# A change to a kernel

A Trainium2 kernel in Tile. Each change is traced through the code before it is run; then its result is given, and at the end why.

## The inputs

From the reference program:

~~~python
D_MODEL = 1024
BATCH = 1
SEQ = 512
DEPTH = 1
HEAD_DIM = 64
SB_HEADS = 8
DIL_PAIRS = ((128, 1), (512, 4), (2048, 16))
DIL_HEADS_PER_GROUP = 4
DIL_HEADS = DIL_HEADS_PER_GROUP * len(DIL_PAIRS)
SB_WIDTH = SB_HEADS * HEAD_DIM
DIL_WIDTH = DIL_HEADS * HEAD_DIM
DIL_OUT_WIDTH = DIL_HEADS_PER_GROUP * HEAD_DIM
IN_WIDTH = 3 * SB_WIDTH + 3 * DIL_WIDTH + 2 * D_MODEL
D_FF = ((8 * D_MODEL + 3 * 256 - 1) // (3 * 256)) * 256
Q_BLOCK = 128
RMS_EPS = 1e-6
ALIBI_MAX_BIAS = 8.0
SPLITS = tuple(int(c) for c in np.cumsum([SB_WIDTH, SB_WIDTH, SB_WIDTH, DIL_WIDTH, DIL_WIDTH, DIL_WIDTH, D_MODEL]))
kernel_name = "hybrid_stickbreak_dilated_gated"
_drawn_inputs = setup_inputs
def setup_inputs(seed: int = 0) -> dict:
    key = jax.random.key(seed)
    ks = jax.random.split(key, 11)
    f32 = jnp.float32
    def nrm(k, shape, fan_in):
        return jax.random.normal(k, shape, f32) * (fan_in ** -0.5)
    return {
        "x": jax.random.normal(ks[0], (BATCH, SEQ, D_MODEL), f32),
        "norm_mix_g": 1.0 + 0.01 * jax.random.normal(ks[1], (DEPTH, D_MODEL), f32),
        "w_in": nrm(ks[2], (DEPTH, D_MODEL, IN_WIDTH), D_MODEL),
        "w_sb_up": nrm(ks[3], (DEPTH, SB_WIDTH, D_MODEL), SB_WIDTH),
        "w_dil_up": nrm(ks[4], (DEPTH, DIL_OUT_WIDTH, D_MODEL), DIL_OUT_WIDTH),
        "w_out": nrm(ks[5], (DEPTH, D_MODEL, D_MODEL), D_MODEL),
        "norm_ffn_g": 1.0 + 0.01 * jax.random.normal(ks[6], (DEPTH, D_MODEL), f32),
        "w_ffn_in": nrm(ks[7], (DEPTH, D_MODEL, 2 * D_FF), D_MODEL),
        "w_ffn_out": nrm(ks[8], (DEPTH, D_FF, D_MODEL), D_FF),
        "norm_final_g": 1.0 + 0.01 * jax.random.normal(ks[9], (D_MODEL,), f32),
    }
def setup_inputs(seed=0):
    import zlib
    import numpy as np
    out = dict(_drawn_inputs(seed))
    spreads = {}
    factors = {'norm_mix_g': 8.0, 'norm_ffn_g': 7.821, 'norm_final_g': 5.701}
    for name, (base, spread) in spreads.items():
        noise = np.random.default_rng([zlib.crc32(name.encode()), seed]).standard_normal(out[name].shape)
        drawn = base * np.exp(spread * noise) if base else spread * noise
        out[name] = __import__('jax').numpy.asarray(drawn.astype(out[name].dtype))
    for name, factor in factors.items():
        out[name] = (out[name] * factor).astype(out[name].dtype)
    return out
~~~

## The kernel

This version passes the check below.

~~~python
import math
from contextlib import ExitStack, nullcontext
import concourse.bass as bass
import concourse.bass_isa as bass_isa
import concourse.tile as tile
from concourse import mybir
from concourse._compat import with_exitstack
from concourse.masks import make_identity
F32 = mybir.dt.float32
F32R = mybir.dt.float32r
BF16 = mybir.dt.bfloat16
AF = mybir.ActivationFunctionType
ALU = mybir.AluOpType
P = 128
S = 512
D = 1024
KD = D // P
DFF = 2816
KF = DFF // P
EPS = 1e-6
NEG = -(2.0 ** 100)
NOSYNC = mybir.DependencyInfo(mybir.DependencyClass.NoSync, mybir.DependencyReason.SCHED_ONLY)
BANKS = {"proj": 2, "att": 5, "o": 1}
RAW, NT, NR, NQ, NS = 3, 10, 9, 16, 10
@with_exitstack
def trunk_kernel(ctx, tc, xT, gains, w_in, w_up, w_o, w_f, w_d, bias, out):
    nc = tc.nc
    V, A, G, T = nc.vector, nc.scalar, nc.gpsimd, nc.tensor
    cp = ctx.enter_context(tc.tile_pool(name="cp", bufs=1))
    wp = ctx.enter_context(tc.tile_pool(name="wp", bufs=3))
    xp = ctx.enter_context(tc.tile_pool(name="xp", bufs=1))
    pp = ctx.enter_context(tc.tile_pool(name="pp", bufs=2, space=bass.MemoryType.PSUM))
    def bank(tag, name):
        return pp.tile([P, S], F32, tag=tag, name=name, bufs=BANKS[tag])
    warm = cp.tile([P, P], BF16)
    V.memset(warm, 0.0)
    pw = bank("o", "warm")
    for _ in range(9):
        T.matmul(pw, warm, warm.unsqueeze(1).to_broadcast([P, 4, P]), start=True, stop=True)
    A.preload_act_table_set("natural_log_exp_and_others")
    chunks = []
    def add_chunks(ap, n, per):
        for i in range(n):
            chunks.append((ap[i], per))
    add_chunks(w_in, 46, 1024)
    add_chunks(w_up, 8, 768)
    add_chunks(w_o, 8, 1024)
    add_chunks(w_f, 44, 1024)
    for f in range(KD):
        for o, n in ((0, 1024), (1024, 1024), (2048, 768)):
            chunks.append((w_d[f][:, o:o + n], n))
    raws, parts = {}, {}
    state = {"dma": 0, "split": 0}
    def dma_chunk(i):
        ap, n = chunks[i]
        r = wp.tile([P, 1024], F32, tag="raw", name=f"raw{i}", bufs=RAW)
        nc.sync.dma_start(out=r[:, :n], in_=ap)
        raws[i] = r
    def split_chunk(i):
        n = chunks[i][1]
        r = raws.pop(i)
        hi = wp.tile([P, 1024], F32R, tag="whi", name=f"whi{i}")
        lo = wp.tile([P, 1024], F32R, tag="wlo", name=f"wlo{i}")
        A.copy(hi[:, :n], r[:, :n])
        V.tensor_tensor(out=lo[:, :n], in0=r[:, :n], in1=hi[:, :n].bitcast(F32), op=ALU.subtract)
        parts[i] = (hi, lo)
    def weights(i, ahead=2):
        with tc.high_priority() if i > 4 else nullcontext():
            while state["split"] <= min(i + ahead, len(chunks) - 1):
                j = state["split"]
                while state["dma"] <= min(j + 2, len(chunks) - 1):
                    dma_chunk(state["dma"])
                    state["dma"] += 1
                split_chunk(j)
                state["split"] += 1
        return parts[i]
    def mm3(ps, shi, slo, mhi, mlo, first, last):
        T.matmul(ps, shi, mhi, start=first, stop=False)
        T.matmul(ps, shi, mlo, start=False, stop=False)
        T.matmul(ps, slo, mhi, start=False, stop=last)
    def split_to(hi, lo, src):
        A.copy(hi, src)
        V.tensor_tensor(out=lo, in0=src, in1=hi.bitcast(F32), op=ALU.subtract)
    xs, xh, xl = [], [], []
    sqp = ctx.enter_context(tc.tile_pool(name="sqp", bufs=2))
    gt = cp.tile([P, 24], F32)
    nc.gpsimd.dma_start(out=gt, in_=gains)
    def norm_split(k, x, gcol, hi, lo):
        g = gt[:, gcol + k:gcol + k + 1]
        i = A.mul(hi, x, g)
        V.scalar_tensor_tensor(out=lo, in0=x, scalar=g, in1=hi.bitcast(F32), op0=ALU.mult, op1=ALU.subtract)
        return i
    def norm_square(k, x, acc, name, after=None):
        sq = acc if k == 0 else sqp.tile([P, S], F32, tag="sq", name=f"sq{name}_{k}")
        i = A.activation(sq, x, AF.Square)
        if after is not None:
            tc.add_manual_dep(i.ins, after.ins.name, NOSYNC, reason="issue order")
        if k:
            G.tensor_tensor(out=acc, in0=acc, in1=sq, op=ALU.add)
    attp = tc.tile_pool(name="attp", bufs=1)
    ap_ = attp.__enter__()
    acc1 = cp.tile([P, S], F32, tag="acc", name="acc1")
    for i in range(2):
        raws[i] = wp.tile([P, 1024], F32, tag="raw", name=f"raw{i}", bufs=RAW)
        parts[i] = tuple(wp.tile([P, 1024], F32R, tag=f"w{t}", name=f"w{t}{i}") for t in ("hi", "lo"))
    state.update(dma=2, split=2)
    for k in range(KD):
        if k % 2 == 0:
            cs = slice(k * P, (k + 2) * P)
            for i in range(2):
                nc.sync.dma_start(out=raws[i][:, cs], in_=w_in[i][:, cs])
                if i == 0:
                    x = ap_.tile([P, S], F32, tag="t", name=f"x{k}", bufs=NT)
                    nc.sync.dma_start(out=x, in_=xT[k])
                    xs.append(x)
        else:
            x = ap_.tile([P, S], F32, tag="t", name=f"x{k}", bufs=NT)
            nc.sync.dma_start(out=x, in_=xT[k])
            xs.append(x)
    for k in range(KD):
        cs = slice(k * P, (k + 2) * P)
        if k % 2 == 0:
            split_to(parts[0][0][:, cs], parts[0][1][:, cs], raws[0][:, cs])
        hi = xp.tile([P, S], F32R, tag=f"xh{k}", name=f"xh{k}")
        lo = xp.tile([P, S], F32R, tag=f"xl{k}", name=f"xl{k}")
        last_split = norm_split(k, xs[k], 0, hi, lo)
        if k % 2 == 0:
            split_to(parts[1][0][:, cs], parts[1][1][:, cs], raws[1][:, cs])
        xh.append(hi)
        xl.append(lo)
    for k in range(KD):
        norm_square(k, xs[k], acc1, "1", last_split)
    ident = cp.tile([P, P], F32)
    make_identity(nc, ident)
    idb = cp.tile([P, P], BF16)
    V.tensor_copy(idb, ident)
    ones = cp.tile([P, P], F32)
    G.memset(ones, 1.0)
    mh = cp.tile([P, 8], F32)
    G.memset(mh, -0.5)
    tri0 = ap_.tile([P, S], F32, tag="t", name="tri0", bufs=NT)[:, :P]
    G.memset(tri0, -1.0)
    G.affine_select(out=tri0, in_=tri0, pattern=[[-1, P]], compare_op=ALU.is_ge, fill=0.0, base=0, channel_multiplier=1)
    tri = cp.tile([P, P], F32R)
    V.tensor_copy(tri, tri0)
    mask0 = ap_.tile([P, S], F32, tag="t", name="mask0", bufs=NT)[:, :2 * P].rearrange("p (a b) -> p a b", a=2)
    G.memset(mask0, NEG)
    G.affine_select(out=mask0, in_=mask0, pattern=[[0, 2], [-1, P]], compare_op=ALU.is_ge, fill=0.0, base=0, channel_multiplier=1)
    mask = cp.tile([P, 2, P], BF16)
    V.tensor_copy(mask, mask0)
    def blk(t, kind, c):
        if kind == 0:
            return t[:, c * P:(c + 1) * P]
        return t.rearrange("p (i c) -> p c i", c=4)[:, c, :]
    def row_factors(acc, sq, n, name):
        ps = bank("o" if name in "12" else "att", f"ss{name}")
        for t in (acc, sq):
            for j in range(n if t is not None else 0):
                T.matmul(ps[:, j:j + 1], blk(t, j // 4, j % 4), ones[:, 0:1], start=t is acc and j == 0,
                         stop=t is sq or sq is None, skip_group_check=True)
        ms = cp.tile([P, 8], F32, tag="ms", name=f"ms{name}")
        i = V.tensor_scalar(out=ms[:, :n], in0=ps[:, :n], scalar1=1.0 / D, scalar2=EPS, op0=ALU.mult, op1=ALU.add)
        r = cp.tile([P, 8], F32, tag="r", name=f"r{name}")
        G.tensor_tensor(out=r[:, :n], in0=ms[:, :n], in1=mh[:, :n], op=ALU.pow)
        return r, i
    def broadcast_rows(r, c0, n, name):
        dg = sqp.tile([P, S], F32, tag="sq", name=f"dg{name}")
        for c in range(n):
            d = dg[:, c * P:(c + 1) * P]
            if c % 2:
                A.mul(d, ident, r[:, c:c + 1])
            else:
                V.tensor_scalar_mul(d, ident, r[:, c:c + 1])
        ps = bank("o" if name in "12" else "att", f"rb{name}")
        T.matmul(ps[:, :n * P], ones, dg[:, :n * P], start=True, stop=True)
        return ps
    with tc.high_priority():
        r1, _ = row_factors(acc1, None, 8, "1")
        rbp = broadcast_rows(r1, 0, 4, "1")
        rb = cp.tile([P, S], F32, tag="rb", name="rb1")
        V.tensor_copy(rb, rbp)
    ci = [0]
    def next_weights(ahead=2):
        w = weights(ci[0], ahead)
        ci[0] += 1
        return w
    def product(ps, mh_, ml_, w, nk, first=True, last=True, k0=0):
        hi, lo = w
        for k in range(nk):
            cs = slice(k * P, (k + 1) * P)
            mm3(ps, hi[:, cs], lo[:, cs], mh_[k0 + k], ml_[k0 + k], first and k == 0, last and k == nk - 1)
    def proj_feature(name, scale=None, ps=None):
        if ps is None:
            ps = bank("proj", f"pj{name}")
            product(ps, xh, xl, next_weights(), KD)
        o = ap_.tile([P, S], F32, tag="qk", name=name, bufs=NQ)
        with tc.high_priority():
            if scale is None:
                V.tensor_tensor(out=o, in0=ps, in1=rb, op=ALU.mult)
            else:
                V.scalar_tensor_tensor(out=o, in0=ps, scalar=scale, in1=rb, op0=ALU.mult, op1=ALU.mult)
        return o
    def proj_token(name, kind, wide):
        v = ap_.tile([P, 4, wide], F32, tag=name, name=name)
        nk = 1024 // wide
        if wide == 512:
            banks = [bank("att", f"pv{name}{c}") for c in range(4)]
            order = [(j, c) for j in range(KD // nk) for c in range(4)]
            w = {}
        else:
            w = {0: next_weights(), 1: next_weights(1)}
            order = [(j, c) for c in range(4) for j in range(KD // nk)]
            banks = {}
        for j, c in order:
            if j not in w:
                w[j] = next_weights()
            if c not in banks if wide != 512 else False:
                banks[c] = bank("proj", f"pv{name}{c}")
            ps = banks[c][:, :wide]
            whi, wlo = w[j]
            for i in range(nk):
                k = j * nk + i
                cs = slice(i * wide, (i + 1) * wide)
                mm3(ps, blk(xh[k], kind, c), blk(xl[k], kind, c), whi[:, cs], wlo[:, cs], k == 0, k == KD - 1)
            if j == KD // nk - 1:
                with tc.high_priority():
                    A.mul(v[:, c, :], ps, r1[:, 4 * kind + c:4 * kind + c + 1])
        return v
    def tt(name):
        return ap_.tile([P, S], F32, tag="t", name=name, bufs=NT)
    def rt(name):
        return ap_.tile([P, S], F32R, tag="rr", name=name, bufs=NR)
    def stack(name):
        return ap_.tile([P, S], F32R, tag="st", name=name, bufs=NS)
    o_hi, o_lo = [], []
    def split_out(name, src):
        if name[0] == "s":
            hi = ap_.tile([P, S], F32R, tag=f"oh{name}", name=f"oh{name}")
            lo = ap_.tile([P, S], F32R, tag=f"ol{name}", name=f"ol{name}")
        else:
            hi, lo = stack(f"oh{name}"), stack(f"ol{name}")
        split_to(hi, lo, src)
        o_hi.append(hi)
        o_lo.append(lo)
    def sb_pair(n, q, k, v, hb):
        hs = [slice(0, 64), slice(64, 128)]
        ks, qa, qb = [], [], []
        for h in range(2):
            ks.append(stack(f"ks{n}{h}"))
            qa.append(stack(f"qa{n}{h}"))
            qb.append(stack(f"qb{n}{h}"))
            A.copy(ks[h][hs[0]], k[hs[h]])
            V.tensor_tensor(out=ks[h][hs[1]], in0=k[hs[h]], in1=ks[h][hs[0]].bitcast(F32), op=ALU.subtract)
            for r in hs:
                A.copy(qa[h][r], q[hs[h]])
                V.tensor_tensor(out=qb[h][r], in0=q[hs[h]], in1=qa[h][r].bitcast(F32), op=ALU.subtract)
        def score(ps, o, h, a, start):
            ps = ps[:, o:o + S - a * P]
            if a < 3:
                T.matmul(ps, ks[h][:, a * P:(a + 1) * P], qa[h][:, a * P:], start=start, stop=False, skip_group_check=True)
                T.matmul(ps, ks[h][:, a * P:(a + 1) * P], qb[h][:, a * P:], start=False, stop=False, skip_group_check=True)
            else:
                T.matmul(ps, k[hs[h], a * P:], q[hs[h], a * P:], start=start, stop=False, skip_group_check=True)
        def scores(name, parts, masked):
            ps = bank("att", f"z{n}{name}")
            for i, (h, a, o) in enumerate(parts):
                score(ps, o, h, a, i == 0)
            T.matmul(ps.rearrange("p (a b) -> p a b", b=P)[:, masked, :], idb, mask[:, :len(parts)], start=False, stop=False, skip_group_check=True)
            return ps
        def breaks(name, ps):
            t = tt(f"t{n}{name}")
            A.activation(t, ps, AF.Abs)
            A.activation(t, t, AF.Exp, scale=-1.0)
            A.activation(t, t, AF.Ln, bias=1.0)
            V.scalar_tensor_tensor(out=t, in0=ps, scalar=0.0, in1=t, op0=ALU.max, op1=ALU.add)
            hi, lo = rt(f"h{n}{name}"), rt(f"l{n}{name}")
            split_to(hi, lo, t)
            T.matmul(ps, tri, hi, start=False, stop=False, skip_group_check=True)
            T.matmul(ps, tri, lo, start=False, stop=True, skip_group_check=True)
            return ps, t
        def total(name, t):
            r = tt(f"r{n}{name}")
            G.partition_all_reduce(r, t, P, bass_isa.ReduceOp.add)
            return r
        def later(ps, t, cs, r):
            V.tensor_tensor(out=t[:, cs], in0=ps[:, cs], in1=r, op=ALU.subtract)
            A.activation(t[:, cs], t[:, cs], AF.Exp)
        def plain(ps, t, cols):
            v = lambda y: y.rearrange("p (a b) -> p a b", b=P)[:, cols, :]
            A.activation(v(t), v(ps), AF.Exp)
        z13 = [scores(f"x{h}", [(h, 1, 0), (h, 3, 384)], slice(0, 4, 3)) for h in range(2)]
        z2 = scores("y", [(0, 2, 0), (1, 2, 256)], slice(0, 4, 2))
        b13 = [breaks(f"x{h}", z13[h]) for h in range(2)]
        b2 = breaks("y", z2)
        r13 = [total(f"x{h}", b13[h][1]) for h in range(2)]
        r2 = total("y", b2[1])
        plain(*b2, slice(0, 4, 2))
        for h in range(2):
            o = 256 * h
            later(*b2, slice(o + 128, o + 256), r13[h][:, 384:512])
            G.tensor_tensor(out=r2[:, o + 128:o + 256], in0=r2[:, o + 128:o + 256], in1=r13[h][:, 384:512], op=ALU.add)
            plain(*b13[h], slice(0, 4, 3))
            later(*b13[h], slice(128, 384), r2[:, o:o + 256])
            G.tensor_tensor(out=r13[h][:, 128:384], in0=r13[h][:, 128:384], in1=r2[:, o:o + 256], op=ALU.add)
        z0 = [scores(f"z{h}", [(h, 0, 0)], slice(0, 1)) for h in range(2)]
        b0 = [breaks(f"z{h}", z0[h]) for h in range(2)]
        for h in range(2):
            plain(*b0[h], slice(0, 1))
            later(*b0[h], slice(128, 512), r13[h][:, 0:384])
        po = bank("o", f"o{n}")
        for a in range(4):
            for h in range(2):
                if a == 0:
                    m = b0[h][1]
                elif a == 1:
                    m = b13[h][1][:, 0:384]
                elif a == 2:
                    m = b2[1][:, 256 * h:256 * h + 256]
                else:
                    m = b13[h][1][:, 384:512]
                c = (hb + h) * 64
                T.matmul(po[hs[h], a * P:], v[:, a, c:c + 64], m, start=a == 0, stop=a == 3, skip_group_check=True)
        split_out(f"s{n}", po)
    def dil_pair(n, q, k, v):
        hs = [slice(0, 64), slice(64, 128)]
        ptiles = []
        for h in range(2):
            sl = 2 * n + h
            pr, tl = [], []
            for g in range(3):
                ps = bank("att", f"d{n}{h}{g}")
                for c in range(4):
                    T.matmul(blk(ps, g, c), blk(k[g][hs[h]], g, c), blk(q[g][hs[h]], g, c), start=True, stop=True)
                pr.append(ps)
            ps = bank("att", f"d{n}{h}3")
            for c in range(3):
                T.matmul(ps[:, (c + 1) * P:(c + 2) * P], blk(k[0][hs[h]], 0, c), blk(q[0][hs[h]], 0, c + 1), start=True, stop=True)
            pr.append(ps)
            for g in range(4):
                t = tt(f"p{n}{h}{g}")
                b = bt[:, sl, g, :]
                if g == 0:
                    vt = lambda y: y.rearrange("p (c i) -> p c i", c=4)
                    bb = b.unsqueeze(1).to_broadcast([P, 4, P])
                elif g < 3:
                    vt = lambda y: y.rearrange("p (i c) -> p i c", c=4)
                    bb = b.unsqueeze(2).to_broadcast([P, P, 4])
                else:
                    vt = lambda y: y[:, P:].rearrange("p (c i) -> p c i", c=3)
                    bb = b.unsqueeze(1).to_broadcast([P, 3, P])
                V.tensor_tensor(out=vt(t), in0=vt(pr[g]), in1=bb, op=ALU.add)
                tl.append(t)
            m = tt(f"m{n}{h}")
            V.tensor_tensor(out=m, in0=tl[0], in1=tl[1], op=ALU.max)
            V.tensor_tensor(out=m, in0=m, in1=tl[2], op=ALU.max)
            V.tensor_tensor(out=m[:, P:], in0=m[:, P:], in1=tl[3][:, P:], op=ALU.max)
            mb = tt(f"mb{n}{h}")
            G.partition_all_reduce(mb, m, P, bass_isa.ReduceOp.max)
            for g in range(4):
                s = slice(P if g == 3 else 0, S)
                V.tensor_tensor(out=tl[g][:, s], in0=tl[g][:, s], in1=mb[:, s], op=ALU.subtract)
                A.activation(tl[g][:, s], tl[g][:, s], AF.Exp)
            G.tensor_tensor(out=m, in0=tl[0], in1=tl[1], op=ALU.add)
            G.tensor_tensor(out=m, in0=m, in1=tl[2], op=ALU.add)
            G.tensor_tensor(out=m[:, P:], in0=m[:, P:], in1=tl[3][:, P:], op=ALU.add)
            ptiles.append((tl, m))
        pn = bank("o", f"n{n}")
        for g in range(3):
            for c in range(4):
                for h in range(2):
                    cl = (2 * n + h) * 64
                    T.matmul(blk(pn[hs[h]], g, c), v[g][:, c, cl:cl + 64], blk(ptiles[h][0][g], g, c),
                             start=g == 0 and c == 0, stop=False, skip_group_check=True)
        for c in range(3):
            for h in range(2):
                cl = (2 * n + h) * 64
                T.matmul(pn[hs[h], (c + 1) * P:(c + 2) * P], v[0][:, c, cl:cl + 64], ptiles[h][0][3][:, (c + 1) * P:(c + 2) * P],
                         start=False, stop=c == 2, skip_group_check=True)
        pl = bank("att", f"dl{n}")
        for h in range(2):
            T.matmul(pl[hs[h]], ones[:, :64], ptiles[h][1], start=True, stop=True)
        rl = tt(f"rl{n}")
        V.reciprocal(rl, pl)
        V.tensor_tensor(out=rl, in0=pn, in1=rl, op=ALU.mult)
        split_out(f"d{n}", rl)
    vs = None
    for n in range(4):
        first = [None, None]
        if n == 0:
            first = [bank("proj", f"first{i}") for i in range(2)]
            w = [next_weights(1 - i) for i in range(2)]
            for j in range(KD):
                for i in range(2):
                    cs = slice(j * P, (j + 1) * P)
                    mm3(first[i], w[i][0][:, cs], w[i][1][:, cs], xh[j], xl[j], j == 0, j == KD - 1)
        q = proj_feature(f"sq{n}", 0.125, first[0])
        k = proj_feature(f"sk{n}", None, first[1])
        if n == 0:
            vs = proj_token("vs", 0, 512)
        sb_pair(n, q, k, vs, 2 * n)
    bt = ap_.tile([P, 4, 512], F32, tag="vs", name="bt").rearrange("p a (b c) -> p a b c", b=4)
    nc.gpsimd.dma_start(out=bt.rearrange("p a b c -> p (a b c)"), in_=bias)
    qd, kd, vd = [], [], []
    for g in range(3):
        qd.append([proj_feature(f"dq{g}{i}", 0.125) for i in range(2)])
        kd.append([proj_feature(f"dk{g}{i}") for i in range(2)])
        if g == 0:
            vd.append(proj_token("vd0", 0, 256))
    v12 = proj_token("vd12", 1, 512)
    vd += [v12[:, :, 0:256], v12[:, :, 256:512]]
    for n in range(2):
        dil_pair(n, [t[n] for t in qd], [t[n] for t in kd], vd)
    gs, gd = [], []
    for f in range(KD):
        gs.append(proj_feature(f"gs{f}"))
        gd.append(proj_feature(f"gd{f}"))
    mhi, mlo = [], []
    for f in range(KD):
        whi, wlo = next_weights()
        p1 = bank("att", f"us{f}")
        product(p1, o_hi, o_lo, (whi, wlo), 4)
        p2 = bank("att", f"ud{f}")
        product(p2, o_hi, o_lo, (whi[:, 512:], wlo[:, 512:]), 2, k0=4)
        A.activation(gs[f], gs[f], AF.Sigmoid)
        A.activation(gd[f], gd[f], AF.Sigmoid)
        V.tensor_tensor(out=gs[f], in0=p1, in1=gs[f], op=ALU.mult)
        V.tensor_tensor(out=gd[f], in0=p2, in1=gd[f], op=ALU.mult)
        V.tensor_tensor(out=gs[f], in0=gs[f], in1=gd[f], op=ALU.add)
        hi = xp.tile([P, S], F32R, tag=f"xh{f}", name=f"mh{f}")
        lo = xp.tile([P, S], F32R, tag=f"xl{f}", name=f"ml{f}")
        split_to(hi, lo, gs[f])
        mhi.append(hi)
        mlo.append(lo)
    attp.__exit__(None, None, None)
    fp = ctx.enter_context(tc.tile_pool(name="fp", bufs=1))
    x2, uh, ul = [], [], []
    acc2 = cp.tile([P, S], F32, tag="acc", name="acc2")
    xall = fp.tile([P, KD, S], F32)
    for f in range(KD):
        x = xall[:, f, :]
        nc.gpsimd.dma_start(out=x, in_=xT[f])
        ps = bank("proj", f"po{f}")
        product(ps, mhi, mlo, next_weights(), KD)
        V.tensor_tensor(out=x, in0=ps, in1=x, op=ALU.add)
        hi = fp.tile([P, S], F32R, tag=f"uh{f}", name=f"uh{f}")
        lo = fp.tile([P, S], F32R, tag=f"ul{f}", name=f"ul{f}")
        norm_split(f, x, 8, hi, lo)
        norm_square(f, x, acc2, "2")
        x2.append(x)
        uh.append(hi)
        ul.append(lo)
    with tc.high_priority():
        r2, _ = row_factors(acc2, None, 4, "2")
        rbp2 = broadcast_rows(r2, 0, 4, "2")
        rb2 = cp.tile([P, S], F32, tag="rb", name="rb2")
        V.tensor_copy(rb2, rbp2)
    hh, hl = [], []
    for i in range(KF):
        pg = bank("att", f"pg{i}")
        product(pg, uh, ul, next_weights(), KD)
        pu = bank("att", f"pu{i}")
        product(pu, uh, ul, next_weights(), KD)
        a = fp.tile([P, S], F32, tag="fa", name=f"fa{i}", bufs=2)
        b = fp.tile([P, S], F32, tag="fb", name=f"fb{i}", bufs=2)
        V.tensor_tensor(out=a, in0=pg, in1=rb2, op=ALU.mult)
        A.activation(a, a, AF.Silu)
        V.tensor_tensor(out=b, in0=pu, in1=rb2, op=ALU.mult)
        V.tensor_tensor(out=a, in0=a, in1=b, op=ALU.mult)
        if i < KD:
            hi = xp.tile([P, S], F32R, tag=f"xh{i}", name=f"hh{i}")
            lo = xp.tile([P, S], F32R, tag=f"xl{i}", name=f"hl{i}")
        else:
            hi = fp.tile([P, S], F32R, tag=f"hh{i}", name=f"hh{i}")
            lo = fp.tile([P, S], F32R, tag=f"hl{i}", name=f"hl{i}")
        split_to(hi, lo, a)
        hh.append(hi)
        hl.append(lo)
    acc3 = cp.tile([P, S], F32, tag="acc", name="acc3")
    def finish_block(f, ps, cs):
        x = x2[f][:, cs]
        added = V.tensor_tensor(out=x, in0=ps[:, cs], in1=x, op=ALU.add)
        if f < KD - 1:
            sq = acc3 if f == 0 else sqp.tile([P, S], F32, tag="sq", name=f"sq3_{f}")
            A.activation(sq, x, AF.Square)
            if f:
                G.tensor_tensor(out=acc3, in0=acc3, in1=sq, op=ALU.add)
        else:
            A.activation(lsq[:, cs], x, AF.Square)
        A.mul(x, x, gt[:, 16 + f:17 + f])
        return added
    for f in range(KD - 1):
        ps = bank("proj", f"pd{f}")
        for j, nk in ((0, 8), (8, 8), (16, 6)):
            product(ps, hh, hl, next_weights(), nk, j == 0, j == 16, k0=j)
        finish_block(f, ps, slice(0, S))
    ws = [next_weights(2 - j) for j in range(3)]
    lsq = sqp.tile([P, S], F32, tag="sq", name="lsq")
    hs = S // 2
    def scale_rows(cs, rb3, rs3, parts, after=()):
        for i, (eng, f, n) in enumerate(parts):
            y = xall[:, f:f + n, cs]
            if eng is G:
                for j in range(n):
                    G.tensor_tensor(out=y[:, j], in0=y[:, j], in1=rs3, op=ALU.mult)
                continue
            op = V.tensor_tensor(out=y, in0=y, in1=rb3[:, :hs].unsqueeze(1).to_broadcast([P, n, hs]), op=ALU.mult)
            if after:
                tc.add_manual_dep(op.ins, after[min(i // 2, len(after) - 1)].ins.name, NOSYNC, reason="issue order")
        for _, f, n in parts:
            nc.sync.dma_start(out=out[f:f + n, :, cs].rearrange("f p t -> p f t"), in_=xall[:, f:f + n, cs])
    pending = None
    for half in range(2):
        cs = slice(half * hs, (half + 1) * hs)
        ps = bank("proj", f"pd7{half}")
        for w, j, nk in zip(ws, (0, 8, 16), (8, 8, 6)):
            product(ps[:, cs], [t[:, cs] for t in hh], [t[:, cs] for t in hl], w, nk, j == 0, j == 16, k0=j)
        added = finish_block(KD - 1, ps, cs)
        if half:
            pw = bank("proj", "warm2")
            for _ in range(4):
                T.matmul(pw, warm, warm.unsqueeze(1).to_broadcast([P, 4, P]), start=True, stop=True)
        r3, ms3 = row_factors(acc3[:, cs], lsq[:, cs], 2, f"3{half}")
        rb3 = broadcast_rows(r3, 0, 2, f"3{half}")
        rs3 = sqp.tile([P, S], F32, tag="sq", name=f"rs3{half}")[:, :hs]
        A.copy(rs3, rb3[:, :hs])
        if half:
            scale_rows(*pending, [(V, 0, 2), (V, 2, 2), (V, 4, 2), (G, 6, 2)], after=(added, ms3))
            scale_rows(cs, rb3, rs3, [(V, 0, 1), (V, 1, 2), (V, 3, 2), (G, 6, 2), (V, 5, 1)])
        pending = (cs, rb3, rs3)
def _layout(inputs, np):
    def feature(w, cols):
        k = w.shape[0] // P
        return w[:, cols].reshape(k, P, P).transpose(1, 0, 2).reshape(P, k * P)
    def token(w, wide):
        n = D * wide // (P * 1024)
        return list(w.reshape(n, D // (P * n), P, wide).transpose(0, 2, 1, 3).reshape(n, P, 1024))
    def fb(c0, i):
        return slice(c0 + i * P, c0 + (i + 1) * P)
    w = inputs["w_in"][0]
    ch = []
    for n in range(4):
        ch.append(feature(w, fb(0, n)))
        ch.append(feature(w, fb(512, n)))
        if n == 0:
            ch += token(w[:, 1024:1536], 512)
    for g in range(3):
        ch += [feature(w, fb(1536, 2 * g + i)) for i in range(2)]
        ch += [feature(w, fb(2304, 2 * g + i)) for i in range(2)]
        if g == 0:
            ch += token(w[:, 3072:3328], 256)
    ch += token(w[:, 3328:3840], 512)
    for f in range(KD):
        ch.append(feature(w, fb(3840, f)))
        ch.append(feature(w, fb(4864, f)))
    wf, wd = inputs["w_ffn_in"][0], inputs["w_ffn_out"][0]
    fch = []
    for i in range(KF):
        fch.append(feature(wf, fb(0, i)))
        fch.append(feature(wf, fb(DFF, i)))
    up = [np.concatenate([feature(inputs["w_sb_up"][0], fb(0, f)), feature(inputs["w_dil_up"][0], fb(0, f))], axis=1) for f in range(KD)]
    gains = [inputs[n].reshape(KD, P).transpose(1, 0) for n in ("norm_mix_g", "norm_ffn_g", "norm_final_g")]
    return {
        "in_xT_dram": inputs["x"][0].transpose(1, 0).reshape(KD, P, S),
        "in_gains_dram": np.concatenate(gains, axis=1),
        "in_w_in_dram": np.stack(ch),
        "in_w_up_dram": np.stack(up),
        "in_w_out_dram": np.stack([feature(inputs["w_out"][0], fb(0, f)) for f in range(KD)]),
        "in_w_ffn_in_dram": np.stack(fch),
        "in_w_ffn_out_dram": np.stack([feature(wd, fb(0, f)) for f in range(KD)]),
    }
def _alibi(np):
    slopes = np.exp2(-8.0 * np.arange(1, 13, dtype=np.float32) / np.float32(12)).astype(np.float32)
    kk, qq = np.arange(P)[:, None], np.arange(P)[None, :]
    t = np.zeros((P, 4, 4, P), np.float32)
    for h in range(4):
        same = (kk % 4) == (qq % 4)
        cases = [
            (slopes[h], qq - kk, qq >= kk, 1),
            (slopes[4 + h], qq - kk, qq >= kk, 4),
            (slopes[8 + h], qq // 4 - kk // 4, same & (qq >= kk), 16),
            (slopes[h], P + qq - kk, kk >= qq, 1),
        ]
        for g, (sl, dist, ok, dil) in enumerate(cases):
            t[:, h, g, :] = np.where(ok, -(sl * (dist * dil).astype(np.float32)), np.float32(-1e30))
    return t.reshape(P, 16 * P)
def kernel(**inputs):
    import numpy as np
    import concourse.bacc as bacc
    from concourse.bass_utils import run_bass_kernel_spmd
    inputs = {n: np.asarray(a) for n, a in inputs.items()}
    arrays = {n: np.ascontiguousarray(a) for n, a in _layout(inputs, np).items()}
    arrays["in_bias_dram"] = _alibi(np)
    nc = bacc.Bacc("TRN2", target_bir_lowering=False, num_devices=1)
    args = [nc.dram_tensor(n, a.shape, mybir.dt.from_np(a.dtype), kind="ExternalInput").ap() for n, a in arrays.items()]
    args.append(nc.dram_tensor("out_0_dram", (KD, P, S), F32, kind="ExternalOutput").ap())
    with tile.TileContext(nc, schedule_with_timeline_sim=True) as tc:
        trunk_kernel(tc, *args)
    r = run_bass_kernel_spmd(nc, [arrays], core_ids=[0])
    got = r.results[0]["out_0_dram"]
    return np.ascontiguousarray(got.reshape(D, S).transpose(1, 0)).reshape(1, S, D)
~~~

## The check

Each version is built for the chip and then run in the instruction-level simulator with its race detector on. The run must end, and the outputs must be finite and agree with the reference within bounds. A version can fail by a data race, a semaphore race, a deadlock, NaN or inf, wrong values, a read of memory that it has not written, or a refusal by the build. The simulator fills memory that was never written with NaN and refuses most reads of bytes that still belong to an earlier tile. Tile gives a tile its slot at its first write; tiles of one tag take their slots in the order in which the code first writes them, while other ready work may be reordered; a deadlock over slots is found when the kernel is built.

## Change 1, to the kernel above

~~~diff
--- before.py
+++ after.py
@@ -21,7 +21,7 @@
 NEG = -(2.0 ** 100)
 NOSYNC = mybir.DependencyInfo(mybir.DependencyClass.NoSync, mybir.DependencyReason.SCHED_ONLY)
 BANKS = {"proj": 2, "att": 5, "o": 1}
-RAW, NT, NR, NQ, NS = 3, 10, 9, 16, 10
+RAW, NT, NR, NQ, NS = 3, 12, 12, 16, 4
 @with_exitstack
 def trunk_kernel(ctx, tc, xT, gains, w_in, w_up, w_o, w_f, w_d, bias, out):
     nc = tc.nc
@@ -143,6 +143,8 @@
     G.affine_select(out=tri0, in_=tri0, pattern=[[-1, P]], compare_op=ALU.is_ge, fill=0.0, base=0, channel_multiplier=1)
     tri = cp.tile([P, P], F32R)
     V.tensor_copy(tri, tri0)
+    less = cp.tile([P, P], F32R)
+    V.tensor_scalar_mul(less, ones, -1.0)
     mask0 = ap_.tile([P, S], F32, tag="t", name="mask0", bufs=NT)[:, :2 * P].rearrange("p (a b) -> p a b", a=2)
     G.memset(mask0, NEG)
     G.affine_select(out=mask0, in_=mask0, pattern=[[0, 2], [-1, P]], compare_op=ALU.is_ge, fill=0.0, base=0, channel_multiplier=1)
@@ -244,29 +246,16 @@
         o_lo.append(lo)
     def sb_pair(n, q, k, v, hb):
         hs = [slice(0, 64), slice(64, 128)]
-        ks, qa, qb = [], [], []
-        for h in range(2):
-            ks.append(stack(f"ks{n}{h}"))
-            qa.append(stack(f"qa{n}{h}"))
-            qb.append(stack(f"qb{n}{h}"))
-            A.copy(ks[h][hs[0]], k[hs[h]])
-            V.tensor_tensor(out=ks[h][hs[1]], in0=k[hs[h]], in1=ks[h][hs[0]].bitcast(F32), op=ALU.subtract)
-            for r in hs:
-                A.copy(qa[h][r], q[hs[h]])
-                V.tensor_tensor(out=qb[h][r], in0=q[hs[h]], in1=qa[h][r].bitcast(F32), op=ALU.subtract)
-        def score(ps, o, h, a, start):
-            ps = ps[:, o:o + S - a * P]
-            if a < 3:
-                T.matmul(ps, ks[h][:, a * P:(a + 1) * P], qa[h][:, a * P:], start=start, stop=False, skip_group_check=True)
-                T.matmul(ps, ks[h][:, a * P:(a + 1) * P], qb[h][:, a * P:], start=False, stop=False, skip_group_check=True)
-            else:
-                T.matmul(ps, k[hs[h], a * P:], q[hs[h], a * P:], start=start, stop=False, skip_group_check=True)
-        def scores(name, parts, masked):
-            ps = bank("att", f"z{n}{name}")
-            for i, (h, a, o) in enumerate(parts):
-                score(ps, o, h, a, i == 0)
-            T.matmul(ps.rearrange("p (a b) -> p a b", b=P)[:, masked, :], idb, mask[:, :len(parts)], start=False, stop=False, skip_group_check=True)
-            return ps
+        zx = [bank("att", f"zx{n}{h}") for h in range(2)]
+        zy = bank("att", f"zy{n}")
+        def place(h, a):
+            if a == 2:
+                return zy[:, 256 * h:256 * h + 256]
+            return zx[h][:, 0:384] if a == 1 else zx[h][:, 384:512]
+        def score(ps, h, a, start):
+            T.matmul(ps, k[hs[h], a * P:(a + 1) * P], q[hs[h], a * P:], start=start, stop=False, skip_group_check=True)
+        def masked(ps, blocks, m):
+            T.matmul(ps.rearrange("p (a b) -> p a b", b=P)[:, blocks, :], idb, mask[:, :m], start=False, stop=False, skip_group_check=True)
         def breaks(name, ps):
             t = tt(f"t{n}{name}")
             A.activation(t, ps, AF.Abs)
@@ -275,51 +264,55 @@
             V.scalar_tensor_tensor(out=t, in0=ps, scalar=0.0, in1=t, op0=ALU.max, op1=ALU.add)
             hi, lo = rt(f"h{n}{name}"), rt(f"l{n}{name}")
             split_to(hi, lo, t)
-            T.matmul(ps, tri, hi, start=False, stop=False, skip_group_check=True)
-            T.matmul(ps, tri, lo, start=False, stop=True, skip_group_check=True)
-            return ps, t
-        def total(name, t):
-            r = tt(f"r{n}{name}")
-            G.partition_all_reduce(r, t, P, bass_isa.ReduceOp.add)
-            return r
-        def later(ps, t, cs, r):
-            V.tensor_tensor(out=t[:, cs], in0=ps[:, cs], in1=r, op=ALU.subtract)
-            A.activation(t[:, cs], t[:, cs], AF.Exp)
-        def plain(ps, t, cols):
-            v = lambda y: y.rearrange("p (a b) -> p a b", b=P)[:, cols, :]
-            A.activation(v(t), v(ps), AF.Exp)
-        z13 = [scores(f"x{h}", [(h, 1, 0), (h, 3, 384)], slice(0, 4, 3)) for h in range(2)]
-        z2 = scores("y", [(0, 2, 0), (1, 2, 256)], slice(0, 4, 2))
-        b13 = [breaks(f"x{h}", z13[h]) for h in range(2)]
-        b2 = breaks("y", z2)
-        r13 = [total(f"x{h}", b13[h][1]) for h in range(2)]
-        r2 = total("y", b2[1])
-        plain(*b2, slice(0, 4, 2))
+            return t, (hi, lo)
+        def take(ps, w, parts, cs, last=False):
+            for i, t in enumerate(parts):
+                T.matmul(ps, w, t[:, cs], start=False, stop=last and i == 1, skip_group_check=True)
+        for h, a, start in ((0, 2, True), (1, 1, True), (0, 1, True), (1, 3, False), (0, 3, False)):
+            score(place(h, a), h, a, start)
+        for h in range(2):
+            masked(zx[h], slice(0, 4, 3), 2)
+        zz = [bank("att", f"zz{n}{h}") for h in range(2)]
+        score(zy[:, 256:], 1, 2, False)
+        for h in range(2):
+            score(zz[h], h, 0, True)
+        masked(zy, slice(0, 4, 2), 2)
+        for h in range(2):
+            masked(zz[h], slice(0, 1), 1)
+        bx = [breaks(f"x{h}", zx[h]) for h in range(2)]
+        by = breaks("y", zy)
+        bz = [breaks(f"z{h}", zz[h]) for h in range(2)]
+        full = slice(0, S)
+        for h in range(2):
+            take(zx[h], tri, bx[h][1], full)
+        take(zy, tri, by[1], full)
         for h in range(2):
             o = 256 * h
-            later(*b2, slice(o + 128, o + 256), r13[h][:, 384:512])
-            G.tensor_tensor(out=r2[:, o + 128:o + 256], in0=r2[:, o + 128:o + 256], in1=r13[h][:, 384:512], op=ALU.add)
-            plain(*b13[h], slice(0, 4, 3))
-            later(*b13[h], slice(128, 384), r2[:, o:o + 256])
-            G.tensor_tensor(out=r13[h][:, 128:384], in0=r13[h][:, 128:384], in1=r2[:, o:o + 256], op=ALU.add)
-        z0 = [scores(f"z{h}", [(h, 0, 0)], slice(0, 1)) for h in range(2)]
-        b0 = [breaks(f"z{h}", z0[h]) for h in range(2)]
-        for h in range(2):
-            plain(*b0[h], slice(0, 1))
-            later(*b0[h], slice(128, 512), r13[h][:, 0:384])
+            take(zy[:, o + 128:o + 256], less, bx[h][1], slice(384, 512), h == 1)
+            take(zx[h][:, 256:384], less, bx[h][1], slice(384, 512))
+            take(zx[h][:, 128:384], less, by[1], slice(o, o + 256), True)
+        A.activation(by[0], zy, AF.Exp)
+        for h in range(2):
+            A.activation(bx[h][0], zx[h], AF.Exp)
+        for h in range(2):
+            take(zz[h], tri, bz[h][1], full)
+            take(zz[h][:, 128:512], less, bx[h][1], slice(0, 384))
+            take(zz[h][:, 256:512], less, by[1], slice(256 * h, 256 * h + 256))
+            take(zz[h][:, 384:512], less, bx[h][1], slice(384, 512), True)
+            A.activation(bz[h][0], zz[h], AF.Exp)
         po = bank("o", f"o{n}")
-        for a in range(4):
+        for a in (3, 2, 1, 0):
             for h in range(2):
                 if a == 0:
-                    m = b0[h][1]
+                    m = bz[h][0]
                 elif a == 1:
-                    m = b13[h][1][:, 0:384]
+                    m = bx[h][0][:, 0:384]
                 elif a == 2:
-                    m = b2[1][:, 256 * h:256 * h + 256]
+                    m = by[0][:, 256 * h:256 * h + 256]
                 else:
-                    m = b13[h][1][:, 384:512]
+                    m = bx[h][0][:, 384:512]
                 c = (hb + h) * 64
-                T.matmul(po[hs[h], a * P:], v[:, a, c:c + 64], m, start=a == 0, stop=a == 3, skip_group_check=True)
+                T.matmul(po[hs[h], a * P:], v[:, a, c:c + 64], m, start=a == 3, stop=a == 0, skip_group_check=True)
         split_out(f"s{n}", po)
     def dil_pair(n, q, k, v):
         hs = [slice(0, 64), slice(64, 128)]
~~~

### Trace

1. Hunks in order.
 - Constants: tag `t` 10→12, `rr` 9→12, `st` 10→4; `qk` stays at 16.
 - `less`: a new [128,128] F32R tile in `cp`, equal to `ones` times -1.
 - `sb_pair` scores: the stacked `ks/qa/qb` split goes. Direct F32 matmuls with K=64 go into `zx[0]`, `zx[1]`, `zy`, `zz[0]`, `zz[1]`, all of tag `att` (5 banks).
 - `breaks` returns `t, (hi, lo)`. `total`, `later`, `plain` go; `take` replaces them with matmuls against `tri` and `less`.
 - `po` is accumulated in the order a = 3, 2, 1, 0, with start at a=3 and stop at a=0.

2. Space. `attp` holds t 12×2048, rr 12×2048, qk 16×2048, st 4×2048, vs 8192, vd0 4096, vd12 8192, and eight `ohs/ols` tiles at 2048. That is 24576+24576+32768+8192+8192+4096+8192+16384 = 126976. Add `wp` 36864, `xp` 32768, `sqp` 4096: 200704. `cp` is 256+96+2048+512+256+512+32+512+512+512+32+32+2048 = 7360 before padding. The sum is 208064 bytes against about 212992 usable. The earlier sum was 200704+2048+6848 = 209600, so this phase shrinks by 1536 bytes. The `fp` phase only gains 512 bytes, on roughly 191 KiB. Both fit.

3. `less`. `V.tensor_scalar_mul(less, ones, -1.0)` reads `ones`, which `G.memset(ones, 1.0)` writes earlier in the text. Both are in SBUF, the result -1 is exact, and the output dtype is F32R, so it is a legal producer for the F32R `take`. The default tag `less` is used by nothing else.

4. Tag `st` with 4 slots. Does anything still need ten? Only `split_out` for names beginning with "d" calls `stack`: `ohd0, old0, ohd1, old1`. These four live until the mixing loop, and four slots are exactly enough.

5. Tag `rr`. Per pair: 5 `breaks` × 2 = 10 tiles. The `bx` and `by` parts live until the `zz` takes, so all ten can be live at once; 12 slots hold them. In pair n+1 the first two take the spare slots, and the rest wait for pair n's takes, which need nothing from pair n+1. With the former nine slots this would have been a cycle; at 12 there is none.

6. Tag `t`. A pair uses five. The opening uses x0–x7, tri0, mask0 = 10. `dil_pair` uses 6 per head, 12 for both, then `rl` as the thirteenth; `mb` of head 0 is free after its subtractions, which precede `rl`. This closes.

7. Tag `att`. First writes occur in the order zy, zx1, zx0, zz0, zz1: five tiles on five banks, although `bank` was called for zx first. A slot belongs to the first write, so the call order is harmless. For n=0, the four `pvvs` banks are freed by `A.mul` into `v`, which does not depend on scores. Pair n+1's zy waits for an `att` bank released by pair n's Exp reads, and those wait only on pair n's own takes. No cycle is found.

8. Score flags. `(0,2,True)` writes zy columns 0–255 and clears written bits for the whole bank. `(1,1,True)` and `(0,1,True)` do so for zx1 and zx0, columns 0–383. `(1,3,False)` and `(0,3,False)` then meet clear bits in 384–511 and overwrite. `score(zy[:, 256:], 1, 2, False)` overwrites 256–511 likewise. `zz` is started at full width 512. Every column is written before the masks add. The masks land on blocks {0,3} of zx, {0,2} of zy and {0} of zz, which are exactly the diagonal blocks.

9. Could zy suffer a collision of row tiles? h=0 uses partitions 0–63 and h=1 uses 64–127, and the Trainium skill, on PSUM, warns that TensorE writes from different row tiles may not hit one bank at once. Between the two zy scores stand four other scores and the two `masked(zx[h], ...)` with K=128. `(0,1)` and `(0,3)` use the row groups of the first zy score, and each mask covers all row groups, so the second zy score cannot overlap the first. zx0 and zz0 see only h=0 scores, zx1 and zz1 only h=1; the remaining writers are K=128. The code order separates them; a reorder that would remove every separator is not suggested by the operands, since `idb` and `mask` are ready early and all scores share the same q and k.

10. `breaks` reads `ps` with Abs on ScalarE, then with `scalar_tensor_tensor` on VectorE (one PSUM input). The takes write the same bank afterwards, and bank tracking orders them. Hardware allows a synchronised read in the middle of a group. The removed all-reduces took their waits with them, but their consumers are gone too.

11. Values of the takes. zy columns are q=256..511 for each head; `less` with `bx[h]` columns 384:512 (block 3, q=384..511) goes to o+128..o+256. zx columns 0–383 are q=128..511: block 3 goes to 256:384, and block 2 (`o..o+256`, q=256..511) goes to 128:384. zz: block 1 goes to 128:512 (384 wide), block 2 to 256:512, block 3 to 384:512. Widths agree everywhere. `less` summed over K gives minus the column total on every partition, as the all-reduce and subtraction gave. hi+lo keeps the precision already used for `tri`.

12. Masked elements: `ps` is about -2^100, so Exp(-|z|) is 0, Ln(1) is 0, max(ps,0) is 0, and t=0; they add nothing to totals. The final full-width Exp gives 0 there. Exp overwrites `bx[h][0]` and `by[0]`, while the later zz takes read the separate `hi, lo`, so no data is lost.

13. Stop flags: the final zx take covers only 128:384, but Exp reads the whole bank. The skill says the last flag has no effect on hardware, and the bytes are written. Tile orders Exp after all earlier writers of that tile.

14. `po`. a=3 with start, h=0 on partitions 0–63 and h=1 on 64–127, so different quadrants, each clearing its own bits across the bank. Then a=2 writes 256–511: 256–383 overwrite, 384–511 add. a=1 and a=0 extend leftward in the same way, and a=0 covers 0–511. K=128 for all, hence one row tile. `m` widths 128, 256, 384, 512 match. `split_out` reads after all eight.

15. Operands: `k[hs[1], ...]` and `q[hs[1], ...]` both start at partition 64 with K=64, and widths are at most 512 F32. F32R `tri`/`less` pair with F32R `hi`/`lo`. Full F32 scores lose nothing against the removed split.

16. Weighing: no fault was followed to a failure. The riskiest new access is the h=1 zy score into a bank already written by the other row tile, closed by the K=128 `masked(zx[h], slice(0, 4, 3), 2)` before it. Next is the `rr` count, closed by 10 ≤ 12. The forecast is a pass.

Verdict before the run: it passes the check (chance of passing: 87 in 100).

### Result

The version failed with a data race.

~~~text
PsumBankConflict: PSUM bank conflict (core 0): PE WRITE(zy0_435) and the earlier PE WRITE(zy0_435) both use PSUM bank 4, partitions 0-31, and nothing orders them: the earlier instruction is PE instruction #172 and engine PE is only synchronized with PE instructions through #159. PSUM collision: two Tensor Engine matmuls from different row tiles (stationary operands at SBUF partitions 0 and 64, tiling mode 64x128) write the same PSUM bank quadrant (partitions 0-127 and 0-127) without ordering. The PE array runs different row tiles of one tiling mode concurrently; on trn2 this is NRT error 1004 (PSUM_COLLISION) at 4 or more fp32 columns per matmul and silently wrong sums at 1-2 columns.
Prior Instruction I-436 :  PE Matmult wait:S[DVE_49]>=32 out=[dt.float32@zy0_435_set:[[512, 128], [1, 256]]] in=[dt.float32@sq0_284_set+256:[[512, 64], [1, 256]], dt.float32@sk0_286_set+256:[[512, 64], [1, 128]]] start_tensor_calc=True stop_tensor_calc=False tile_size=(64, 128) tile_position=(0, 0) 
Current Instruction I-445 :  PE Matmult out=[dt.float32@zy0_435_set+256:[[512, 128], [1, 256]]] in=[dt.float32@sq0_284_set+33024:[[512, 64], [1, 256]], dt.float32@sk0_286_set+33024:[[512, 64], [1, 128]]] start_tensor_calc=False stop_tensor_calc=False tile_size=(64, 128) tile_position=(64, 0) 
~~~

## Trying a fix

The message names two PE writes of `zy0_435` in PSUM bank 4: I-436 at columns 0-255 with tile position (0, 0), and I-445 at columns 256-511 with (64, 0), both in mode 64x128. They are `score(place(0, 2), 0, 2, True)` and `score(zy[:, 256:], 1, 2, False)`. PE #172 is the earlier one, and synchronisation reaches only #159. Step 9 named this hazard and closed it by the matmuls standing between, which the check does not accept as an order. The change set it off by replacing the stacked K=128 operands with `k[hs[h], ...]`, K=64. A repair must put both writers on one row tile or in separate banks. Only `zy` mixes heads; five `att` banks are already taken. Zero-padding each head's key block makes both `zy` scores K=128; `zx` and `zz` need nothing.

~~~diff
--- before.py
+++ after.py
@@ -249,4 +249,8 @@
         zx = [bank("att", f"zx{n}{h}") for h in range(2)]
         zy = bank("att", f"zy{n}")
+        kz = ap_.tile([P, 2 * P], F32, tag="kz", name=f"kz{n}")
+        V.memset(kz, 0.0)
+        for h in range(2):
+            V.tensor_copy(kz[hs[h], h * P:(h + 1) * P], k[hs[h], 2 * P:3 * P])
         def place(h, a):
             if a == 2:
@@ -254,5 +258,9 @@
             return zx[h][:, 0:384] if a == 1 else zx[h][:, 384:512]
         def score(ps, h, a, start):
-            T.matmul(ps, k[hs[h], a * P:(a + 1) * P], q[hs[h], a * P:], start=start, stop=False, skip_group_check=True)
+            if a == 2:
+                keys, queries = kz[:, h * P:(h + 1) * P], q[:, a * P:]
+            else:
+                keys, queries = k[hs[h], a * P:(a + 1) * P], q[hs[h], a * P:]
+            T.matmul(ps, keys, queries, start=start, stop=False, skip_group_check=True)
         def masked(ps, blocks, m):
             T.matmul(ps.rearrange("p (a b) -> p a b", b=P)[:, blocks, :], idb, mask[:, :m], start=False, stop=False, skip_group_check=True)
~~~

Every write of `zy` now has K=128 and one row tile, while each `zx` and `zz` bank sees K=64 scores of one head only. The zero rows cancel the other head's finite queries, so values hold. `kz` adds 1024 bytes per partition: 208064 becomes 209088, below the 209600 of the passing kernel. Its one slot waits only on the previous pair's two scores, so no cycle appears. The remaining risk is a second fault in the rewritten takes that the first one hid. Chance of passing: 87 in 100.

The patched version passed the check.

The run confirms that the check accepts `zy` once both heads' scores there have K=128; the patched version was not run on a chip. The patch cures the fault by keeping one row tile in that bank. It gives up the direct K=64 scores for a = 2, and adds a memset and two copies per pair. The cause's "which the check does not accept as an order" is a guess: the printed messages do not show which matmuls were issued between the two. The sentence "A repair must put both writers on one row tile or in separate banks" is too strict: a wait for the first score's completion before the second would order them too. Giving each head its own bank would take a sixth `att` tile beside five banks that the pair already fills.

## Why change 1 failed

The deciding rule is in the message and on the Trainium skill's PSUM page: different row tiles may not access one bank at the same time, and software must synchronize them. Tile gives two TensorE instructions queue order only, which is not enough across row tiles.

In the passing kernel `z2` held both heads too, but its scores used the stacked K=128 tiles, so both covered every row group.

On a chip, overlapping writes would raise error 1004 at this width. Whether these two overlap, with other matmuls printed between them, is not run and is unclear.

The trace in hindsight. Step 9 named the exact pair and the right rule, then closed it with "the second zy score cannot overlap the first". It took the matmuls between the scores, chiefly `masked(zx[h], slice(0, 4, 3), 2)`, as an ordering. None is a semaphore wait. The added wording that a reorder "is not suggested by the operands" was also unchecked: the order of the instructions between I-436 and I-445 is not shown.

The question to ask of the printed code was whether anything in `sb_pair` makes PE wait on a semaphore for the first `zy` score before the second. Nothing does, and step 1 noted only that the stacking goes, without asking what it had protected. Step 16 repeats the error by calling the mask the closing line.

Step 5's aside that nine `rr` slots would have been a cycle does not follow: the tenth tile, `bz[1]`'s `lo`, would need only a slot of `bx[0]`, which the `zz[0]` takes free without reading it.

To carry over. When a change puts matmuls on different row tiles, as K=64 slices at partitions 0 and 64 do, check that no two row tiles of one tiling mode write the same PSUM bank quadrant without a completion wait or an explicit drain between them; do not count queue order, or matmuls placed in between in the code, as either.
